# A change to a kernel

A Trainium2 kernel in Tile. Each change is traced through the code before it is run; then its result is given, and at the end why.

## The inputs

From the reference program:

~~~python
D_MODEL = 2048
BATCH = 1
SEQ = 256
DEPTH = 2
HEAD_DIM = 64
RWKV_HEADS = 12
ATTN_HEADS = 12
GMLP_GROUPS = 8
RWKV_WIDTH = RWKV_HEADS * HEAD_DIM
ATTN_WIDTH = ATTN_HEADS * HEAD_DIM
GMLP_WIDTH = GMLP_GROUPS * HEAD_DIM
MIX_WIDTH = RWKV_WIDTH + ATTN_WIDTH + GMLP_WIDTH
DECAY_LORA = 64
AICL_LORA = 64
GATE_LORA = 128
RWKV_COLS = 3 * RWKV_WIDTH + DECAY_LORA + AICL_LORA + GATE_LORA
ATTN_COLS = 3 * ATTN_WIDTH
GMLP_COLS = 2 * GMLP_WIDTH
IN_COLS = RWKV_COLS + ATTN_COLS + GMLP_COLS
DIL_PAIRS = ((128, 1), (512, 4), (2048, 16))
Q_BLOCK = 128
ROPE_THETA = 500000.0
ROT_DIM = HEAD_DIM // 4
GMLP_CHUNK = 128
D_FF = 5632
CONV_WIDTH = 3
NORM_EPS = 1e-6
GN_EPS = 1e-5
RWKV_LN_EPS = 64e-5
DECAY_SCALE = math.exp(-0.5)
NEG_INF = -1e30
kernel_name = "hybrid_rwkv7_dilated_attn_gmlp_trunk"
_drawn_inputs = setup_inputs
def setup_inputs(seed: int = 0) -> dict:
    key = jax.random.key(seed)
    keys = jax.random.split(key, 32)
    counter = [0]
    def nxt():
        kk = keys[counter[0]]
        counter[0] += 1
        return kk
    f32 = jnp.float32
    nrm = lambda shape, scale: scale * jax.random.normal(nxt(), shape, f32)
    gain = lambda shape: 1.0 + nrm(shape, 0.05)
    L, D = DEPTH, D_MODEL
    return {
        "x": jax.random.normal(nxt(), (BATCH, SEQ, D), f32),
        "positions": jnp.broadcast_to(jnp.arange(SEQ, dtype=jnp.int32), (BATCH, SEQ)),
        "norm_mix_pre": gain((L, D)),
        "norm_mix_post": gain((L, D)),
        "norm_ffn_pre": gain((L, D)),
        "norm_ffn_post": gain((L, D)),
        "w_in": nrm((L, D, IN_COLS), D ** -0.5),
        "rwkv_mu": jax.random.uniform(nxt(), (L, RWKV_COLS), f32),
        "rwkv_w0": nrm((L, RWKV_WIDTH), 1.0),
        "rwkv_w2": nrm((L, DECAY_LORA, RWKV_WIDTH), DECAY_LORA ** -0.5),
        "rwkv_a0": nrm((L, RWKV_WIDTH), 0.5),
        "rwkv_a2": nrm((L, AICL_LORA, RWKV_WIDTH), AICL_LORA ** -0.5),
        "rwkv_g2": nrm((L, GATE_LORA, RWKV_WIDTH), GATE_LORA ** -0.5),
        "rwkv_k_k": 0.85 + nrm((L, RWKV_WIDTH), 0.05),
        "rwkv_k_a": gain((L, RWKV_WIDTH)),
        "rwkv_r_k": nrm((L, RWKV_HEADS, HEAD_DIM), 0.1),
        "rwkv_ln_g": gain((L, RWKV_WIDTH)),
        "rwkv_ln_b": nrm((L, RWKV_WIDTH), 0.02),
        "attn_norm_g": gain((L, ATTN_WIDTH)),
        "gmlp_ln_g": gain((L, GMLP_WIDTH)),
        "gmlp_ln_b": nrm((L, GMLP_WIDTH), 0.02),
        "gmlp_ws": nrm((L, GMLP_GROUPS, GMLP_CHUNK, GMLP_CHUNK), GMLP_CHUNK ** -0.5),
        "gmlp_bs": 1.0 + nrm((L, GMLP_GROUPS, GMLP_CHUNK), 0.1),
        "gmlp_norm_g": gain((L, GMLP_WIDTH)),
        "w_out": nrm((L, MIX_WIDTH, D), MIX_WIDTH ** -0.5),
        "ffn_up": nrm((L, D, 2 * D_FF), D ** -0.5),
        "ffn_conv_w": nrm((L, CONV_WIDTH, 2 * D_FF), CONV_WIDTH ** -0.5),
        "ffn_conv_b": nrm((L, 2 * D_FF), 0.02),
        "ffn_down": nrm((L, D_FF, D), D_FF ** -0.5),
    }
def setup_inputs(seed=0):
    import zlib
    import numpy as np
    out = dict(_drawn_inputs(seed))
    spreads = {}
    factors = {'rwkv_k_k': 8.0, 'rwkv_ln_b': 5.201, 'gmlp_ln_g': 3.288, 'gmlp_ln_b': 8.0}
    for name, (base, spread) in spreads.items():
        noise = np.random.default_rng([zlib.crc32(name.encode()), seed]).standard_normal(out[name].shape)
        drawn = base * np.exp(spread * noise) if base else spread * noise
        out[name] = __import__('jax').numpy.asarray(drawn.astype(out[name].dtype))
    for name, factor in factors.items():
        out[name] = (out[name] * factor).astype(out[name].dtype)
    return out
~~~

## The kernel

This version passes the check below. Parts that the changes do not touch are left out, as marked.

~~~python
import math
from contextlib import ExitStack
import numpy as np
import concourse.bass as bass
import concourse.tile as tile
from concourse import mybir
from concourse._compat import with_exitstack
F32 = mybir.dt.float32
F32R = mybir.dt.float32r
F16 = mybir.dt.float16
BF16 = mybir.dt.bfloat16
I32 = mybir.dt.int32
U8 = mybir.dt.uint8
AF = mybir.ActivationFunctionType
ALU = mybir.AluOpType
AX = mybir.AxisListType
P = 128
D = 2048
S = 256
L = 2
HD = 64
RW = 768
AW = 768
GW = 512
NP = 6
RCOLS = 2560
ACOLS = 2304
GCOLS = 1024
DFF = 5632
NU = DFF // P
KT = D // P
GRP = 11
NORM_EPS = 1e-6
GN_EPS = 1e-5
LN_EPS = 64e-5
DECAY = math.exp(-0.5)
THETA = 500000.0
NEG = -1e30
OSHAPE = (128, 2, 2048)
PC = dict(npre=0, nffn=16, mu=32, a0=52, kk=58, ka=64, rk=70, an=76, gn=82, bs=86)
NPC = 94
NCV = 352
PR = dict(lng=0, lnb=768, glng=1536, glnb=2048, nmp=2560, nfp=4608)
NPR = 6656
CS = dict(ident=0, tri=128, lnc=258, ind=642, inv=644)
NCS = 652
LEVELS = [1, 2, 4, 8, 16, 32, 64]
@with_exitstack
def tile_trunk(ctx, tc, x_d, xt_d, pos_d, cst_d, lvl_d, pcol_d, pcv_d, prow_d,
               win_r, win_t, wo1, wo2, wup, wdn, w2_d, a2_d, g2_d, gws_d, out_d):
    nc = tc.nc
    V, A, G, T = nc.vector, nc.scalar, nc.gpsimd, nc.tensor
    PS = bass.MemoryType.PSUM
    NB, RB = 4, 3
    const = ctx.enter_context(tc.tile_pool(name="const", bufs=1))
    wp = ctx.enter_context(tc.tile_pool(name="wp", bufs=NB, side="right"))
    sm = ctx.enter_context(tc.tile_pool(name="sm", bufs=2))
    pmm = ctx.enter_context(tc.tile_pool(name="pmm", bufs=4, space=PS))
    pmx = ctx.enter_context(tc.tile_pool(name="pmx", bufs=4, space=PS))
    ctx.enter_context(tc.manual_schedule())
    def f(ap):
        return ap.bitcast(F32)
# ... lines 63 to 67 left out
    def emit_dma(upto=1 << 30):
        while st["dma"] < min(len(chunks), st["lo"] + RB, upto):
            w = st["dma"]
            src, n = chunks[w]
            raws[w] = wp.tile([P, 1024], F32, name="raw", bufs=RB)
            nc.sync.dma_start(raws[w][:, :n], src)
            st["dma"] += 1
    def emit_hi():
# ... lines 76 to 83 left out
        elif sum(v not in extra for v in range(st["done"], w)) < NB:
            hi = wp.tile([P, 1024], F32R, name="whi")
            lo = wp.tile([P, 1024], F32R, name="wlo")
# ... lines 87 to 93 left out
    def emit_lo():
        w = st["lo"]
        if w < st["hi"]:
            n = chunks[w][1]
            hi, lo = whl[w]
            V.tensor_tensor(lo[:, :n], raws.pop(w)[:, :n], f(hi[:, :n]), op=ALU.subtract)
            st["lo"] += 1
            emit_dma()
    def weight(ahead=0):
        while st["lo"] <= st["done"] + ahead:
            emit_hi()
            emit_lo()
        return whl[st["done"] + ahead]
    def mid():
        emit_hi()
        slot()
    def weight_done():
        del whl[st["done"]]
        st["done"] += 1
        emit_lo()
    def spawn(g):
        live.append(g)
    def slot():
        for g in list(live):
            try:
                next(g)
            except StopIteration:
                live.remove(g)
    def boost():
        emit_hi()
        emit_lo()
    def drain():
        while live:
            slot()
    def step(srcs, fn):
        chunks.extend(srcs)
        steps.append(fn)
    x = const.tile([P, 2, D], F32, name="x")
    cst = const.tile([P, NCS], F32, name="cst")
    pcols = [const.tile([P, NPC], F32, name=f"pcol{l}") for l in range(L)]
    nc.scalar.dma_start(pcols[0], pcol_d[0])
    ones = const.tile([P, 1], F32, name="ones")
    V.memset(ones, 1.0)
    A.copy(const.tile([P, 1], F32, name="table"), ones)
    pos_i = const.tile([P, 2], I32, name="pos_i")
    lvl = const.tile([P, 6, P], BF16, name="lvl")
    msk = const.tile([P, 2 * P], U8, name="msk")
# ... lines 141 to 144 left out
    warm = const.tile([P, 256], BF16, name="warm")
    V.memset(warm, 0.0)
    mhalf = const.tile([P, 24], F32, name="mhalf")
    G.memset(mhalf, -0.5)
    ident_h = const.tile([P, P], F16, name="ident_h")
    sin = const.tile([P, 16], F32, name="sin")
    cos = const.tile([P, 16], F32, name="cos")
    def setup(lvl8):
# ... lines 153 to 161 left out
        pos_f = const.tile([P, 2], F32, name="pos_f")
        V.tensor_copy(pos_f, pos_i)
        ang = const.tile([P, 16], F32, name="ang")
# ... lines 165 to 168 left out
        kr = const.tile([P, 16], F32, name="kr")
# ... lines 170 to 191 left out
    def rsqrt(out, ssq, scale, eps):
        n = ssq.shape[-1]
        t = sm.tile([P, 24], F32, name="rs_t")
        V.tensor_scalar(t[:, :n], ssq, scale, eps, op0=ALU.mult, op1=ALU.add)
        G.tensor_tensor(out, t[:, :n], mhalf[:, :n], op=ALU.pow)
    def sumsq(src, acc, n, junk=None):
        if junk is None:
            junk = pmx.tile([P, 512], F32, name="junk", tag="mx")[:, :n]
        A.activation(junk, src, AF.Square, accum_out=acc)
    both = {}
    def act_tile():
        t = const.tile([P, 2 * S], F32R, name="act", bufs=KT)
        ah, al = t[:, :S], t[:, S:]
        both[id(ah)] = t, ah
        return ah, al
    def t_block(src, gain):
        ps = pmx.tile([P, S], F32, name="ps_t", tag="mx")
        for i in range(2):
            T.transpose(ps[:, i * P:(i + 1) * P], src(i), ident)
        ah, al = act_tile()
        if gain is None:
            A.copy(ah, ps)
            V.tensor_tensor(al, ps, f(ah), op=ALU.subtract)
        else:
            A.activation(ah, ps, AF.Copy, scale=gain)
            V.scalar_tensor_tensor(al, ps, gain, f(ah), op0=ALU.mult, op1=ALU.subtract)
        return ah, al
    def big(n, name):
        return sm.tile([P, 2, ACOLS], F32, name=name, tag="big", bufs=1)[:, :, :n]
    rows_bc = {}
    ready = dict(banks=0)
    def take(n):
        while ready["banks"] + n > 4:
            slot()
        ready["banks"] += n
    def column(o, l):
        return pcols[l][:, o:o + 1]
    def split_hi(act, src, gain):
        ah, al = act_tile()
        A.activation(ah, src, AF.Copy, scale=gain)
        act.append((ah, al))
    def split_lo(act, kt, src, gain):
        ah, al = act[kt]
        V.scalar_tensor_tensor(al, src, gain, f(ah), op0=ALU.mult, op1=ALU.subtract)
    def keep_warm(n):
        ps = pmx.tile([P, 256], F32, name="ps_w0", tag="mx")
        for _ in range(2 * n):
            T.matmul(ps, warm[:, :P], warm, start=True, stop=True)
    def refresh(yg, yl, rs, c, i, on_dve=True, out=False):
        cc = slice(c * 512, (c + 1) * 512)
        y = yg[:, i, cc] if c < 3 else yl[i]
        if on_dve:
            V.scalar_tensor_tensor(x[:, i, cc], y, rs[i], x[:, i, cc], op0=ALU.mult, op1=ALU.add)
        else:
            A.activation(y, y, AF.Copy, scale=rs[i])
            G.tensor_tensor(x[:, i, cc], x[:, i, cc], y, op=ALU.add)
        if out:
            nc.sync.dma_start(out_d[:, i, cc], x[:, i, cc])
    class Wave:
        def __init__(self, tiles, act):
            self.tiles, self.act = tiles, act
            self.base = st["done"]
            self.outs = [t[1]()[:, :S] for t in tiles]
        def part(self, kts, high):
            for kt in kts:
                for e in range(2):
                    hi, lo = weight(self.base + (e if kt < 8 else 2 + e) - st["done"])
                    c = slice(kt % 8 * P, (kt % 8 + 1) * P)
                    ah, al = self.act[kt]
                    if high:
                        T.matmul(self.outs[e], hi[:, c], ah, start=kt == 0, stop=False)
                        T.matmul(self.outs[e], lo[:, c], ah, start=False, stop=False)
                    else:
                        T.matmul(self.outs[e], hi[:, c], al, start=False, stop=kt == 15)
        def done(self):
            for t, ps in zip(self.tiles, self.outs):
                t[2](ps)
    def wave_chunks(tiles, post_in):
        if hasattr(post_in, "room"):
            for q in post_in.rooms:
                extra[len(chunks) + q] = lambda q=q: post_in.room(q)
        chunks.extend((t[0][:, h * 1024:(h + 1) * 1024], 1024) for h in range(2) for t in tiles)
    def rows_of(ss, wait=4, pool=None):
        tot = ss
        if len(ss.shape) == 3:
            tot = sm.tile([P, 2], F32, name="sst")
            V.tensor_reduce(tot, ss, axis=AX.X, op=ALU.add)
        rstd = sm.tile([P, 2], F32, name="rstd")
        rsqrt(rstd, tot, 1.0 / D, NORM_EPS)
        def row():
            for _ in range(wait):
                yield
            ps = (pool or pmx).tile([P, S], F32, name="ps_b1", tag="mm" if pool else "mx")
            for i in range(2):
                T.transpose(ps[:, i * P:(i + 1) * P], rstd[:, i:i + 1].to_broadcast([P, P]), ident)
            bc = sm.tile([P, S], F32, name="bc", bufs=1)
            A.copy(bc, ps)
            rows_bc["rstd"], rows_bc["bc"] = rstd, bc
        spawn(row())
    def stat(ss, c, junk):
        for i in range(2):
            cc = slice(c * 512, (c + 1) * 512)
            sumsq(x[:, i, cc], ss[:, i, c:c + 1], 512, junk[:, i, cc])
    def opening(gain0, act, tiles):
        xt = sm.tile([P, KT, S], F32, name="xt", tag="big", bufs=1)
        def load(c):
            nc.sync.dma_start(xt[:, 4 * c:4 * c + 4], xt_d[:, 4 * c:4 * c + 4])
# ... lines 299 to 325 left out
        def stats():
# ... lines 327 to 334 left out
            ss = pmx.tile([P, 2], F32, name="ps_ss", tag="mx")
# ... lines 336 to 338 left out
            lvl8 = sm.tile([P, 8 * P], F32, name="lvl8", tag="big", bufs=1)
# ... lines 340 to 349 left out
    def boundary(l, gain0, act, post, tiles):
# ... lines 351 to 354 left out
        ss = sm.tile([P, 2, 4], F32, name="ss")
        banks = {}
        def update(c, i, on_dve=True):
            if i or c not in early:
                refresh(yg, yl, rs, c, i, on_dve)
        def tr(g, i):
            if i == 0:
                banks[g] = pmm.tile([P, 2, S], F32, name="ps_t", tag="mm")
            for q in range(2):
                kt = 2 * g + q
                T.transpose(banks[g][:, q, i * P:(i + 1) * P], x[:, i, kt * P:(kt + 1) * P], ident)
        def his(g, g_):
            for kt in range(2 * g, 2 * g_ + 2):
                split_hi(act, banks[kt // 2][:, kt % 2], column(PC[gain0] + kt, l))
        def los(g, g_):
            for kt in range(2 * g, 2 * g_ + 2):
                split_lo(act, kt, banks[kt // 2][:, kt % 2], column(PC[gain0] + kt, l))
# ... lines 372 to 433 left out
    def final(post):
        yg, yl, rs, (early, stats), close = post
        stats[1]()
        for c in (1, 2, 3, 0):
            refresh(yg, yl, rs, c, 1, c > 0, True)
        close()
# ... lines 440 to 458 left out
    def as_steps(src, off, act, k0, nk, n, after, tail=0, more=False, late=0, hold=False):
# ... lines 460 to 465 left out
        def mm(i, sub, hi, lo, k, kt):
            ah, al = act[k0 + kt]
            ps = box["ps"][i, sub.start]
            c = slice(k * n + sub.start, k * n + sub.stop)
            t = slice(i * P, (i + 1) * P)
            T.matmul(ps, ah[:, t], hi[:, c], start=kt == 0, stop=False)
            T.matmul(ps, ah[:, t], lo[:, c], start=False, stop=False)
            T.matmul(ps, al[:, t], hi[:, c], start=False, stop=kt == nk - 1)
        def alloc():
            take(late)
            box["ps"] = {(i, sub.start): pmm.tile([P, 512], F32, name="ps_as", tag="mm")[:, :sub.stop - sub.start]
                         for i, sub in blocks}
# ... lines 478 to 519 left out
    def add(items):
        for srcs, fn in items:
            step(srcs, fn)
    def mixing(l, post_in):
# ... lines 524 to 529 left out
        def col(nm, j=0):
            return pcol[:, PC[nm] + j:PC[nm] + j + 1]
        def tmp(nm, shape, bufs=2, dt=F32, tag=None):
            return env["mp"].tile(shape, dt, name=nm, tag=tag or nm, bufs=bufs)
        def rows(t, nm, *ap):
            nc.gpsimd.dma_start(t, bass.AP(tensor=prow_d.tensor, offset=prow_d.offset + l * NPR + nm,
                                           ap=[[0, P], *ap]))
            return t
        def start():
            boundary(l, "npre", act, post_in(), first)
            mp = env["mp"] = es.enter_context(tc.tile_pool(name=f"mp{l}", bufs=1))
            w2 = env["w2"] = mp.tile([P, 1024], F32, name="w2")
            queue = nc.scalar if l == 0 else nc.gpsimd
            queue.dma_start(w2[:65, :RW], w2_d[l])
            a2 = env["a2"] = mp.tile([P, 1024], F32, name="a2")[:, :RW]
            queue.dma_start(a2[64:128], a2_d[l])
            g2 = env["g2"] = mp.tile([P, RW], F32, name="g2")
            queue.dma_start(g2, g2_d[l])
            omm = env["omm"] = mp.tile([P, 20], F32, name="omm")
            G.tensor_scalar(omm, pcol[:, PC["mu"]:PC["mu"] + 20], -1.0, 1.0, op0=ALU.mult, op1=ALU.add)
            hka = env["hka"] = mp.tile([P, 2, NP], F32, name="hka")
            G.tensor_scalar(hka[:, 0], pcol[:, PC["ka"]:PC["ka"] + NP], 0.5, None, op0=ALU.mult)
            G.tensor_scalar(hka[:, 1], pcol[:, PC["ka"]:PC["ka"] + NP], -0.5, 1.0, op0=ALU.mult, op1=ALU.add)
            ha0 = env["ha0"] = mp.tile([P, NP], F32, name="ha0")
            G.tensor_scalar(ha0, pcol[:, PC["a0"]:PC["a0"] + NP], 0.5, None, op0=ALU.mult)
            rki = env["rki"] = mp.tile([P, NP, 2], F32, name="rki")
            G.tensor_tensor(rki, ind[:, None, :].to_broadcast([P, NP, 2]),
                            pcol[:, PC["rk"]:PC["rk"] + NP, None].to_broadcast([P, NP, 2]), op=ALU.mult)
            env["wa"] = mp.tile([P, S], F32, name="wa")
            env["glo"] = mp.tile([P, S], F32, name="glo")
            env["sig"] = mp.tile([P, 2, RW], F32, name="sig")
            env["vt"] = mp.tile([P, 2, RW], F32, name="vt")
            env["bon"] = mp.tile([P, 2, 12], F32, name="bon")
            spl = mp.tile([P, 20 * P], F32R, name="spl", tag="rows")
# ... lines 564 to 567 left out
            for nm, nb, shape in (("St", 2, [P, 2, HD]), ("A", 1, [P, 4, P]), ("Aqb", 2, [P, 4, P]),
                                  ("Aak", 2, [P, 4, P]), ("Aqk", 2, [P, 4, P])):
                for b in range(nb):
                    t = mp.tile(shape, F32, name=f"{nm}{b}", tag=nm, bufs=nb)
# ... lines 572 to 597 left out
        def rw(t, out, done=None, pool=None):
            def alloc():
                if pool is None:
                    take(1)
                return (pool or pmm).tile([P, 512], F32, name="ps_r", tag="mx" if pool else "mm")
            return (win_r[l, t], alloc,
                    lambda ps: spawn(shifted(ps, t, out, done, pool is None)))
        def rw_tile(t, out, done=None):
            src, alloc, after = rw(t, out, done)
            ws_step(src, act, alloc, after)
        def lora_w():
# ... lines 609 to 615 left out
            for i in range(2):
                for h in range(2):
                    ps = pmx.tile([P, 384], F32, name="ps_w", tag="mx")
# ... lines 619 to 624 left out
        def lora_g():
            glo = env["glo"]
            A.activation(glo, glo, AF.Tanh, scale=0.5)
            V.tensor_scalar(glo, glo, 0.5, 0.5, op0=ALU.mult, op1=ALU.add)
            yield
        def bc4(m):
            return m[:, None, :].to_broadcast([P, 4, P])
        def bc2(m):
            return m[:, None, :].to_broadcast([P, 2, P])
        mst, min_ = msk[:, 0:P], msk[:, P:2 * P]
        krv = {}
        def pair(j):
# ... lines 637 to 641 left out
            cs = pmx.tile([P, 2, 256], F32, name="ps_c", tag="mx")
            for c in range(2):
                T.matmul(cs[:, c, :129], sig[:, c, jc], tri, start=True, stop=True)
            EL = tmp("EL", [P, 2, 129])
            EN = tmp("EN", [P, 2, 129])
# ... lines 647 to 653 left out
            pa = pmx.tile([P, S], F32, name="ps_a", tag="mx")
            T.matmul(pa, a2[64:128, jc], wa[64:128], start=True, stop=True)
            pn = pmx.tile([P, 2, 2], F32, name="ps_n", tag="mx")
# ... lines 657 to 672 left out
            pb = pmx.tile([P, S], F32, name="ps_b", tag="mx")
            for c in range(2):
                T.transpose(pb[:, c * P:(c + 1) * P], rb[:, c].rearrange("p a b -> p (a b)"), ident)
            pv = pmx.tile([P, 2, P], F32, name="ps_v", tag="mx")
# ... lines 677 to 683 left out
            AR = tmp("AR", [P, 2, 2, P])
# ... lines 685 to 691 left out
            prk = pmx.tile([P, 2, 2], F32, name="ps_rk", tag="mx")
# ... lines 693 to 702 left out
            def high(src):
                for h in range(2):
                    A.copy(Sp[hs[h], h], src[hs[h]])
            def low(src):
                for h in range(2):
                    V.tensor_tensor(Sp[hs[1 - h], h], src[hs[h]], f(Sp[hs[h], h]), op=ALU.subtract)
            def products(ps):
                for h in range(2):
                    for c in range(2):
                        T.matmul(ps[h][:, c], Sp[:, h, c], Mv[:, h, c], start=True, stop=False)
                        T.matmul(ps[h][:, c], Sp[:, h, c], Lo[:, h, c], start=False, stop=True)
# ... lines 714 to 730 left out
            ps1 = [pmx.tile([P, 2, 2 * P], F32, name="ps_1", tag="mx") for _ in range(2)]
# ... lines 732 to 741 left out
            X = tmp("X", [P, 4, P], 2, F16)
            M = tmp("M", [P, 4, P], 3, F16, "MQ")
# ... lines 744 to 747 left out
            pk = pmx.tile([P, 2, P], F32, name="ps_k", tag="mx")
# ... lines 749 to 753 left out
            ps3 = [pmx.tile([P, 2, 2 * P], F32, name="ps_3", tag="mx") for _ in range(2)]
# ... lines 755 to 759 left out
            px = pmx.tile([P, 4, P], F32, name="ps_x", tag="mx")
# ... lines 761 to 763 left out
            M = tmp("M", [P, 4, P], 3, F16, "MQ")
# ... lines 765 to 767 left out
            def empty():
                q = tmp("Q", [P, 4, P], 3, F16, "MQ")
                G.memset(q, 0.0)
                return q
            Qn = empty()
            for b in range(1, 6):
                nb = LEVELS[b]
                def half(t, e, u=slice(0, 4)):
                    v = t[:, u].rearrange("p u (n e b) -> p u n e b", e=2, b=nb)[:, :, :, e]
                    return v.rearrange("p u n b -> p (u n) b")
                def unit(ps, u):
                    return ps[:, u:u + 1].rearrange("p u (n b) -> p (u n) b", b=nb)
                def whole(ps):
                    return ps.rearrange("p u (n b) -> p (u n) b", b=nb)
                pq = pmx.tile([P, 4, HD], F32, name="ps_q", tag="mx")
                Q = Qn
                for u in range(4):
                    T.matmul(unit(pq, u), M[:, u], half(X, 0, slice(u, u + 1)), start=True, stop=True)
                A.copy(half(Q, 0), whole(pq))
                if b < 5:
                    M = tmp("M", [P, 4, P], 3, F16, "MQ")
                    V.tensor_tensor(M, Ah, bc4(lvl[:, b + 1]), op=ALU.mult)
                yield
                pd = pmx.tile([P, 2, 4, HD], F32, name="ps_dx", tag="mx")
                for u in range(4):
                    T.matmul(unit(pd[:, 0], u), Tm[:, u], half(Q, 0, slice(u, u + 1)), start=True, stop=True)
                for u in range(4):
                    T.matmul(unit(pd[:, 1], u), Q[:, u], half(Tm, 1, slice(u, u + 1)), start=True, stop=True)
                V.tensor_tensor(half(X, 0), half(X, 0), whole(pd[:, 0]), op=ALU.subtract)
                V.tensor_tensor(half(Tm, 1), half(Tm, 1), whole(pd[:, 1]), op=ALU.subtract)
                if b < 5:
                    Qn = empty()
                yield
            up, dn = slice(0, HD), slice(HD, P)
            pq = pmx.tile([P, 4, P], F32, name="ps_q", tag="mx")
            for u in range(4):
                T.matmul(pq[dn, u, up], Ah[up, u, dn], X[up, u, up], start=True, stop=True)
            Q = tmp("Q", [P, 4, P], 3, F16, "MQ")
            A.copy(Q[dn, :, up], pq[dn, :, up])
            yield
            pd = pmx.tile([P, 4, P], F32, name="ps_dx", tag="mx")
            for u in range(4):
                T.matmul(pd[dn, u, up], Tm[dn, u, dn], Q[dn, u, up], start=True, stop=True)
                T.matmul(pd[up, u, up], Q[dn, u, up], Tm[dn, u, dn], start=True, stop=True)
            V.tensor_scalar(X[dn, :, up], pd[dn, :, up], -1.0, None, op0=ALU.mult)
            V.tensor_scalar(Tm[up, :, dn], pd[up, :, up], -1.0, None, op0=ALU.mult)
            yield
            px = pmx.tile([P, 4, P], F32, name="ps_x2", tag="mx")
            for u in range(4):
                T.matmul(px[:, u], Ah[:, u], X[:, u], start=True, stop=False)
                T.matmul(px[:, u], Al[:, u], X[:, u], start=False, stop=True)
            stage[j] = 2
            if j > 0:
                while not pair_done[j - 1]:
                    yield
            Xf = tmp("Xf", [P, 4, P], 1)
            R = tmp("R", [P, 4, P], 3, F16, "MQ")
            V.tensor_tensor(Xf, bc4(ident), X, op=ALU.subtract)
            V.tensor_tensor(R, Xf, px, op=ALU.subtract)
            yield
            px = pmx.tile([P, 4, P], F32, name="ps_x3", tag="mx")
            for u in range(4):
                T.matmul(px[:, u], R[:, u], Tm[:, u], start=True, stop=True)
            V.tensor_tensor(Xf, Tm, px, op=ALU.add)
            for c in range(2):
                vs = [vt[:, c, j * P + h * HD: j * P + (h + 1) * HD] for h in range(2)]
                pr = pmx.tile([P, 2, HD], F32, name="ps_rr", tag="mx")
                for h in range(2):
                    T.matmul(pr[:, h], Aak[:, 2 * h + c], vs[h], start=True, stop=True)
                Rr = tmp("Rr", [P, 2, HD], 1)
                if c:
                    ps = pmx.tile([P, 2, 2, HD], F32, name="ps_r2", tag="mx")
                    for q in range(2):
                        T.matmul(ps[:, q], AR[:, 1, q], St, start=True, stop=True)
                    A.copy(Rr, pr)
                    V.tensor_tensor(Rr, Rr, ps[:, 0], op=ALU.add)
                    A.copy(Y[:, c, jc], ps[:, 1].rearrange("p h d -> p (h d)"))
                else:
                    A.copy(Rr, pr)
                yield
                pu = pmx.tile([P, 2, HD], F32, name="ps_u", tag="mx")
                for h in range(2):
                    T.matmul(pu[:, h], Xf[:, 2 * h + c], Rr[:, h], start=True, stop=True)
                U = tmp("U", [P, 2, HD])
                A.mul(U, pu, -1.0)
                yield
                py = pmx.tile([P, 2, HD], F32, name="ps_y", tag="mx")
                for h in range(2):
                    T.matmul(py[:, h], Aqk[:, 2 * h + c], vs[h], start=True, stop=False)
                    T.matmul(py[:, h], Aqb[:, 2 * h + c], U[:, h], start=False, stop=True)
                if c == 0:
                    pst = pmx.tile([P, 2, HD], F32, name="ps_s", tag="mx")
                    T.matmul(pst, bk[:, 1], vt[:, 0, jc], start=True, stop=False)
                    T.matmul(pst, bk[:, 0], U, start=False, stop=True)
                py = py.rearrange("p h d -> p (h d)")
                if c:
                    V.tensor_tensor(Y[:, c, jc], Y[:, c, jc], py, op=ALU.add)
                else:
                    St = env["St", j % 2]
                    for h in range(2):
                        V.tensor_scalar(St[hs[h], h], pst[hs[h], h], fac[hs[h]], None, op0=ALU.mult)
                    A.copy(Y[:, c, jc], py)
                yield
            pair_done[j] = True
            if j % 3 == 2:
                yield from rwkv_post(j // 3)
        def rwkv_post(hf):
            prow = rows(tmp("lnr", [P, 2, 384], 1), PR["lng"] + hf * 384, [RW, 2], [1, 384])
            Y, vt, bon, glo, g2 = env["sig"], env["vt"], env["bon"], env["glo"], env["g2"]
            c = slice(hf * 384, (hf + 1) * 384)
            Yh = Y[:, :, c]
            Y4 = Yh.rearrange("p c (h d) -> p c h d", d=HD)
            def bc(ap):
                return ap.rearrange("p (c h) -> p c h", c=2)[:, :, :, None].to_broadcast([P, 2, 6, HD])
            mu = tmp("gmu", [P, 12])
            V.tensor_reduce(mu, Y4, axis=AX.X, op=ALU.add)
            V.tensor_scalar(mu, mu, 1.0 / HD, None, op0=ALU.mult)
            yield
            V.tensor_tensor(Y4, Y4, bc(mu), op=ALU.subtract)
            vh = vt[:, :, c]
            v4 = vh.rearrange("p c (h d) -> p c h d", d=HD)
            b4 = bon[:, :, hf * 6:(hf + 1) * 6][:, :, :, None].to_broadcast([P, 2, 6, HD])
            G.tensor_tensor(v4, v4, b4, op=ALU.mult)
            yield
            sqs = [pmx.tile([P, 512], F32, name="gsq", tag="mx")[:, :384] for i in range(2)]
            for i in range(2):
                A.activation(sqs[i], Yh[:, i], AF.Square)
            yield
            va = tmp("gva", [P, 12])
            for i in range(2):
                V.tensor_reduce(va[:, 6 * i:6 * i + 6], sqs[i].rearrange("p (h d) -> p h d", d=HD), axis=AX.X,
                                op=ALU.add)
            rsqrt(va, va, 1.0 / HD, LN_EPS)
            yield
            yield
            V.tensor_tensor(Y4, Y4, bc(va), op=ALU.mult)
            yield
            for q, (t, op) in enumerate(((Yh, ALU.mult), (vh, ALU.add))):
                for i in range(2):
                    G.tensor_tensor(t[:, i], t[:, i], prow[:, q], op=op)
                    yield
            yield
            V.tensor_tensor(Yh, Yh, vh, op=ALU.add)
            for i in range(2):
                yield
                ps = pmx.tile([P, 384], F32, name="ps_g", tag="mx")
                T.matmul(ps, glo[:, i * P:(i + 1) * P], g2[:, c], start=True, stop=True)
                V.tensor_tensor(Y[:, i, c], Y[:, i, c], ps, op=ALU.mult)
            yield
            env["post", hf] = True
        def rope():
            while not pair_done[NP - 2]:
                yield
            qkv = env["qkv"]
            t1, t2, t3 = (tmp(n, shape, tag=t)[:, :192].rearrange("p (h d) -> p h d", d=8)
                          for n, t, shape in (("ro1", "EL", [P, 258]), ("ro2", "EN", [P, 258]), ("ro3", "kk", [P, S])))
            for i in range(2):
                qk = qkv[:, i, :1536].rearrange("p (h d) -> p h d", d=HD)
                x1, x2 = qk[:, :, 0:8], qk[:, :, 8:16]
                cb = cos[:, i * 8:(i + 1) * 8][:, None, :].to_broadcast([P, 24, 8])
                sb = sin[:, i * 8:(i + 1) * 8][:, None, :].to_broadcast([P, 24, 8])
                G.tensor_tensor(t1, x1, sb, op=ALU.mult)
                G.tensor_tensor(t2, x2, sb, op=ALU.mult)
                yield
                G.tensor_tensor(t3, x2, cb, op=ALU.mult)
                G.tensor_tensor(x1, x1, cb, op=ALU.mult)
                yield
                G.tensor_tensor(x1, x1, t2, op=ALU.subtract)
                G.tensor_tensor(x2, t3, t1, op=ALU.add)
                yield
            env["roped"] = True
        def attention():
            while not all(pair_done) or not env.get("roped"):
                yield
            qkv = env["qkv"]
            env["o"] = o_ = [tmp(f"o_{q}", [P, 2, 256], tag=t) for q, t in enumerate(("Aak", "Aak", "Aqk"))]
            lsum = tmp("lsum", [P, 2, 12], 1)
            sc_ = [tmp("sc", [P, 4, P], n_, tag=t)[:, :3] for t, n_ in (("Aqb", 2), ("Aqb", 2), ("A", 1))]
            pT_ = [tmp("pT", [P, 4, P], n_, tag=t)[:, :3] for t, n_ in (("Aqk", 2), ("Xf", 1))]
            def head_pair(j):
                qT = tmp("qT", [P, 2, S], tag="AR")
                pss = [pmx.tile([P, S], F32, name="ps_qt", tag="mx") for _ in range(2)]
                for s in range(2):
                    for i in range(2):
                        T.transpose(pss[s][:, i * P:(i + 1) * P],
                                    qkv[:, i, s * 768 + j * P: s * 768 + (j + 1) * P], ident)
                    A.copy(qT[:, s], pss[s])
                yield
                ps = [pmx.tile([P, 3, P], F32, name="ps_sc", tag="mx") for _ in range(2)]
                hh = [slice(h * HD, (h + 1) * HD) for h in range(2)]
                for h in range(2):
                    T.matmul(ps[h][:, 0], qT[hh[h], 0, :P], qT[hh[h], 1, :P], start=True, stop=True)
                for h in range(2):
                    T.matmul(ps[h][:, 1:], qT[hh[h], 0, P:], qT[hh[h], 1], start=True, stop=True)
                scs, mxs = [], []
                for h in range(2):
                    sc = sc_[(2 * j + h) % 3]
                    V.scalar_tensor_tensor(sc, ps[h], HD ** -0.5, lnc, op0=ALU.mult, op1=ALU.add)
                    mx = tmp("mx", [P, 2], 4)
                    V.tensor_reduce(mx[:, 0:1], sc[:, 0], axis=AX.X, op=ALU.max, negate=True)
                    V.tensor_reduce(mx[:, 1:2], sc[:, 1:], axis=AX.XY, op=ALU.max, negate=True)
                    scs.append(sc)
                    mxs.append(mx)
                yield
                for h in range(2):
                    for i in range(2):
                        q = scs[h][:, 1:] if i else scs[h][:, 0]
                        A.activation(q, q, AF.Exp, bias=mxs[h][:, i:i + 1],
                                     accum_out=lsum[:, i, 2 * j + h:2 * j + h + 1])
                yield
                pTs = []
                for h in range(2):
                    pt = pmx.tile([P, 3, P], F32, name="ps_pt", tag="mx")
                    for q in range(3):
                        T.transpose(pt[:, q], scs[h][:, q], ident)
                    pT = pT_[h]
                    V.tensor_copy(pT, pt)
                    pTs.append(pT)
                yield
                po = pmx.tile([P, 2, 2, HD], F32, name="ps_o", tag="mx")
                for h in range(2):
                    vs = [qkv[:, c, 1536 + j * P + h * HD:1536 + j * P + (h + 1) * HD] for c in range(2)]
                    T.matmul(po[:, 0, h], pTs[h][:, 0], vs[0], start=True, stop=True)
                    T.matmul(po[:, 1, h], pTs[h][:, 1], vs[0], start=True, stop=False)
                    T.matmul(po[:, 1, h], pTs[h][:, 2], vs[1], start=False, stop=True)
                A.copy(o_[j // 2][:, :, j % 2 * P:(j % 2 + 1) * P], po.rearrange("p i h d -> p i (h d)"))
            gens = [head_pair(j) for j in range(NP)]
            run = []
            n = 0
            while gens or run:
                if gens and len(run) < 2 and n % 2 == 0:
                    run.append(gens.pop(0))
                n += 1
                for g in list(run):
                    try:
                        next(g)
                    except StopIteration:
                        run.remove(g)
                yield
            V.reciprocal(lsum, lsum)
            ss = tmp("oss", [P, 2, 3], 1)
            for q in range(3):
                o4 = o_[q].rearrange("p c (h d) -> p c h d", d=HD)
                G.tensor_tensor(o4, o4, lsum[:, :, 4 * q:4 * q + 4, None].to_broadcast([P, 2, 4, HD]), op=ALU.mult)
            yield
            for q in range(3):
                for i in range(2):
                    sumsq(o_[q][:, i], ss[:, i, q:q + 1], 256)
            yield
            rs = tmp("ors", [P, 2], 1)
            V.tensor_reduce(rs, ss, axis=AX.X, op=ALU.add)
            rsqrt(rs, rs, 1.0 / AW, NORM_EPS)
            yield
            for q in range(3):
                for i in range(2):
                    V.tensor_scalar(o_[q][:, i], o_[q][:, i], rs[:, i:i + 1], None, op0=ALU.mult)
            env["attn"] = True
        def gmlp():
            zu, vv = env["zu"], env["zv"]
            prow = rows(env["zrow"], PR["glng"], [1, 2 * GW])
            gws = tmp("gws", [P, 8, P], 1, tag="w2")
            nc.gpsimd.dma_start(gws, gws_d[l])
            G.affine_select(gws, gws, pattern=[[0, 8], [1, P]], compare_op=ALU.is_ge, fill=0.0,
                            base=0, channel_multiplier=-1)
            v4 = vv.rearrange("p c (g d) -> p c g d", d=HD)
            def bc(ap):
                return ap.rearrange("p (c h) -> p c h", c=2)[:, :, :, None].to_broadcast([P, 2, 8, HD])
            def rb_(nm):
                o = dict(glng=0, glnb=GW)[nm]
                return prow[:, o:o + GW]
            mu = tmp("gmu2", [P, 16], 1)
            V.tensor_reduce(mu, v4, axis=AX.X, op=ALU.add)
            V.tensor_scalar(mu, mu, 1.0 / HD, None, op0=ALU.mult)
            yield
            V.tensor_tensor(v4, v4, bc(mu), op=ALU.subtract)
            yield
            va = tmp("gva2", [P, 16], 1)
            sqs = [pmx.tile([P, 512], F32, name="gsq2", tag="mx") for i in range(2)]
            for i in range(2):
                A.activation(sqs[i], vv[:, i], AF.Square)
            yield
            for i in range(2):
                V.tensor_reduce(va[:, 8 * i:8 * i + 8], sqs[i].rearrange("p (h d) -> p h d", d=HD), axis=AX.X,
                                op=ALU.add)
            rsqrt(va, va, 1.0 / HD, GN_EPS)
            yield
            yield
            V.tensor_tensor(v4, v4, bc(va), op=ALU.mult)
            yield
            for nm, op in (("glng", ALU.mult), ("glnb", ALU.add)):
                for i in range(2):
                    G.tensor_tensor(vv[:, i], vv[:, i], rb_(nm), op=op)
                    yield
            yield
            for b in range(2):
                ps = pmx.tile([P, 4, 2, HD], F32, name="ps_gm", tag="mx")
                for q in range(4):
                    g = b * 4 + q
                    T.matmul(ps[:, q], gws[:, g], vv[:, :, g * HD:(g + 1) * HD], start=True, stop=True)
                for q in range(4):
                    g = b * 4 + q
                    for i in range(2):
                        u = zu[i][:, g * HD:(g + 1) * HD]
                        V.scalar_tensor_tensor(u, ps[:, q, i], col("bs", g), u, op0=ALU.add, op1=ALU.mult)
                yield
            ss = tmp("gss", [P, 2], 1)
            for i in range(2):
                sumsq(zu[i], ss[:, i:i + 1], GW)
            yield
            rsqrt(ss, ss, 1.0 / GW, NORM_EPS)
            yield
            for i in range(2):
                V.tensor_scalar(zu[i], zu[i], ss[:, i:i + 1], None, op0=ALU.mult)
            yield
            env["gmlp"] = True
        first = [rw(0, lambda: env["wa"], lora_w, pmx), rw(1, lambda: env["glo"], lora_g, pmx)]
        wave_chunks(first, post_in)
        steps.append(start)
        spans = [(0, 512), (512, 512), (1024, 512), (1536, 512), (2048, 256), (2304, 512), (2816, 512)]
        def evac_span(a, n):
            def after(i, ps):
                def g():
                    if i:
                        yield
                    while a == ACOLS and not all(pair_done):
                        yield
                    rs = rows_bc["rstd"][:, i:i + 1]
                    if a == 0 and i == 0:
                        env["qkv"] = big(ACOLS, "qkv")
                    if a < ACOLS:
                        A.activation(env["qkv"][:, i, a:a + n], ps, AF.Copy, scale=rs)
                    elif a == ACOLS:
                        if i == 0:
                            zu = tmp("zu", [P, 20 * P], 1, tag="rows")
                            env["zu"], env["zrow"] = [zu[:, :GW], zu[:, GW:2 * GW]], zu[:, 2 * GW:4 * GW]
                        A.activation(env["zu"][i], ps, AF.Gelu_apprx_tanh, scale=rs)
                    else:
                        if i == 0:
                            env["zv"] = tmp("zv", [P, 2, GW], 1, tag="a2")
                        A.activation(env["zv"][:, i], ps, AF.Gelu_apprx_tanh, scale=rs)
                    ready["banks"] -= 1
                    yield
                    if i and a + n == 1536:
                        yield from rope()
                    if i and a + n == ACOLS:
                        yield from attention()
                    if i and a + n == ACOLS + GCOLS:
                        yield from gmlp()
                spawn(g())
            return after
        others = []
        for a, n in spans:
            others += as_steps(win_t[l], a * KT, act, 0, KT, n, evac_span(a, n), late=2)
        def outk(j, which):
            def out():
                if (j >= 2 and not pair_done[j - 2]) or len(krv.get(j, [])) < which:
                    return None
                krv.setdefault(j, []).append(tmp("krv"[which], [P, S]))
                return krv[j][-1]
            return out
        SP_ = 4
        for j in range(NP):
            rw_tile(2 + j, outk(j, 0))
            rw_tile(8 + j, outk(j, 1))
            rw_tile(14 + j, outk(j, 2), lambda j=j: pair(j))
            if j < NP - 1:
                add(others[:SP_])
                del others[:SP_]
        add(others)
        ssq = {}
        def pre1():
            while not all(pair_done):
                slot()
            while not env.get("post", None) and not (env.get(("post", 0)) and env.get(("post", 1))):
                slot()
            Y = env["sig"]
            for j in range(NP):
                yact.append(t_block(lambda i: Y[:, i, j * P:(j + 1) * P], None))
        def pre1b():
            while not env.get("attn"):
                slot()
            for j in range(NP):
                yact.append(t_block(lambda i: env["o"][j // 2][:, i, j % 2 * P:(j % 2 + 1) * P], col("an", j)))
            env["yacc"] = big(D, "yacc")
        def pre2():
            while not env.get("gmlp"):
                slot()
            for j in range(4):
                yact.append(t_block(lambda i: env["zu"][i][:, j * P:(j + 1) * P], col("gn", j)))
            env["gated"] = True
            env["grow"] = rows(tmp("gmp", [P, D], 1, tag="rows"), PR["nmp"], [1, D])
            env["ssq"] = sm.tile([P, 2, 5], F32, name="ssq", bufs=1)
            env["spare"] = lambda: tmp("yl", [P, 512], tag="Aqb")
        def evac1(n):
            def after(i, ps):
                A.copy(env["yacc"][:, i, n * 512:(n + 1) * 512], ps)
            return after
        step([], pre1)
        step([], pre1b)
        for n in range(4):
            add(as_steps(wo1[l], n * 6144, yact, 0, 12, 512, evac1(n)))
        step([], pre2)
        def get(nm):
            return lambda: env[nm]
        for n in range(4):
            add(as_steps(wo2[l], n * 2048, yact, 12, 4, 512, evac_last(n, get("yacc"), get("ssq"), get("grow"), env, ()),
                         tail=2 * (n == 3), more=n >= 1, hold=n == 2))
        def room(q):
            if not env.get("gated"):
                return None
            if q == 1:
                return [tmp("xw", [P, 1024], dt=F32R, bufs=1, tag=t) for t in ("w2", "a2")]
            return [tmp("xw", [P, 2 * RW], dt=F32R, bufs=1, tag=t)[:, :1024] for t in ("sig", "vt")]
        def finish():
            drain()
            return env["yacc"], env["yl"], env["rs"], env["fin"], es.close
        finish.room, finish.rooms = room, (1, 2)
        return finish
    def evac_last(n, yacc, ssq, grow, env, early, out=False):
        def after(i, ps, sub=slice(0, 512)):
            c = slice(n * 512 + sub.start, n * 512 + sub.stop)
            q = n + (sub.start > 0)
            ya, ss = yacc()[:, i, c], ssq()[:, i]
            V.tensor_tensor(ya, ya, ps, op=ALU.add)
            sumsq(ya, ss[:, q:q + 1], sub.stop - sub.start)
            if n < 3:
                G.tensor_tensor(ya, ya, grow()[:, c], op=ALU.mult)
                return
            if q == 3 + i:
                yl = env["spare"]()
                env.setdefault("yl", []).append(yl)
                c = slice(n * 512, (n + 1) * 512)
                (V if early or i else G).tensor_tensor(yl, yacc()[:, i, c], grow()[:, c], op=ALU.mult)
            if i == 0:
                head = env["head"] = sm.tile([P, 2], F32, name="head")
                V.tensor_reduce(head, ssq()[:, :, :3], axis=AX.X, op=ALU.add)
                V.tensor_scalar(head, head, D * NORM_EPS, None, op0=ALU.add)
            head = env["head"][:, i:i + 1]
            if q == 3 and i == 1 and not early:
                env["fin"][1][0]()
            if q == 4:
                V.tensor_tensor(head, head, ss[:, 3:4], op=ALU.add)
            if q == 3 + i:
                rs = sm.tile([P, 1], F32, name=f"rstd2_{i}")
                env.setdefault("rs", []).append(rs)
                def stats():
                    t = sm.tile([P, 24], F32, name="rs_t")[:, :1]
                    V.tensor_scalar(t, ss[:, q:q + 1], head, 1.0 / D, op0=ALU.add, op1=ALU.mult)
                    G.tensor_tensor(rs, t, mhalf[:, :1], op=ALU.pow)
                env.setdefault("fin", (early, []))[1].append(stats)
                if i == 0:
                    if early:
                        stats()
                    else:
                        emit_lo()
                    emit_hi()
                    for c in early:
                        refresh(yacc(), env["yl"], env["rs"], c, 0, c != 2, out)
        return after
    def ffn(l, post_in):
        pcol = pcols[l]
        env = {}
        act = []
        es = ExitStack()
        ng = NU // GRP
        groups = {}
        def cw(tap, t):
            return env["pcv"][:, tap * 88 + t:tap * 88 + t + 1]
        def cb(t):
            return cw(3, t)
        def start():
            boundary(l, "nffn", act, post_in(), first)
            fp = env["fp"] = es.enter_context(tc.tile_pool(name=f"fp{l}", bufs=1))
            env["pcv"] = fp.tile([P, NCV], F32, name="pcv")
            nc.gpsimd.dma_start(env["pcv"], pcv_d[l])
            env["grow"] = fp.tile([P, D], F32, name="growf")
            nc.gpsimd.dma_start(env["grow"], bass.AP(tensor=prow_d.tensor,
                                                     offset=prow_d.offset + l * NPR + PR["nfp"],
                                                     ap=[[0, P], [1, D]]))
            fp.tile([P, 144], F32, name="gapf")
            env["yacc"] = big(D, "yaccf")
            env["ssq"] = sm.tile([P, 2, 5], F32, name="ssq", bufs=1)
            env["spare"] = lambda: fp.tile([P, 512], F32, name="yl", tag="pu", bufs=2)
        def conv(u, ps):
            g, q = divmod(u, GRP)
            fp = env["fp"]
            if q == 0:
                groups[g] = [fp.tile([P, GRP, S], F32R, name=n, bufs=2) for n in ("hh", "hl")]
            hh, hl = groups[g]
            while "bc" not in rows_bc:
                yield
            p = fp.tile([P, 2, S], F32, name="pu", bufs=2)
            if isinstance(ps, list):
                for e in range(2):
# ... lines 1262 to 1272 left out
            for e in range(2):
                c = fp.tile([P, S], F32, name=f"cv{e}", bufs=2)
# ... lines 1275 to 1291 left out
        def unit(u):
            box = {}
            def alloc(e):
                box[e] = pmx.tile([P, 512], F32, name="ps_up", tag="mx")
                return box[e]
            return [(wup[l, 2 * u], lambda: alloc(0), lambda ps: spawn(conv(u, box))),
                    (wup[l, 2 * u + 1], lambda: alloc(1), lambda ps: box.update(done=True))]
        def up(g):
            for q in range(1 if g == 0 else 0, GRP):
                for src, alloc, after in unit(g * GRP + q):
                    ws_step(src, act, alloc, after)
        pss = []
        def alloc0():
            pss.append(pmx.tile([P, 512], F32, name="ps_up", tag="mx")[:, :S])
            return pss[-1]
# ... lines 1307 to 1311 left out
            def pre():
                if g == ng - 1:
                    drain()
                hh, hl = groups[g]
                hk.extend((hh[:, k], hl[:, k]) for k in range(GRP))
            step([], pre)
            for n in range(4):
                def after(i, ps, n=n):
                    ya = env["yacc"][:, i, n * 512:(n + 1) * 512]
                    if g == 0:
                        A.copy(ya, ps)
                    else:
                        V.tensor_tensor(ya, ya, ps, op=ALU.add)
# ... lines 1325 to 1334 left out
        def room(q):
            return [env["fp"].tile([P, 1024], F32R, name=n, bufs=3) for n in ("xhi", "xlo")] if "fp" in env else None
        def finish():
            drain()
            return env["yacc"], env["yl"], env["rs"], env["fin"], es.close
# ... lines 1340 to 1380 left out
    def cols(a):
        return a.reshape(a.shape[0], -1, P).transpose(0, 2, 1)
# ... lines 1383 to 1394 left out
    def ws(w):
        n = w.shape[2] // P
        return np.ascontiguousarray(w.reshape(L, KT, P, n, P).transpose(0, 3, 2, 1, 4)).reshape(L, n, P, KT * P)
    def kt_block(w):
        return w.reshape(L, -1, P, w.shape[2]).transpose(0, 2, 1, 3).reshape(L, P, -1)
# ... lines 1400 to 1417 left out
_ORDER = ["x", "xt", "pos", "cst", "lvl", "pcol", "pcv", "prow", "win_r", "win_t", "wo1", "wo2", "wup", "wdn",
          "w2", "a2", "g2", "gws"]
def kernel(**inputs):
# ... lines 1421 to 1425 left out
    for name in _ORDER:
        a = np.ascontiguousarray(r[name])
        arrays[f"in_{name}_dram"] = a
        args.append(nc.dram_tensor(f"in_{name}_dram", a.shape, mybir.dt.from_np(a.dtype), kind="ExternalInput").ap())
    args.append(nc.dram_tensor("out_0_dram", OSHAPE, F32, kind="ExternalOutput").ap())
# ... lines 1431 to 1435 left out
~~~

## The check

Each version is built for the chip and then run in the instruction-level simulator with its race detector on. The run must end, and the outputs must be finite and agree with the reference within bounds. A version can fail by a data race, a semaphore race, a deadlock, NaN or inf, wrong values, a read of memory that it has not written, or a refusal by the build. The simulator fills memory that was never written with NaN and refuses most reads of bytes that still belong to an earlier tile. Tile gives a tile its slot at its first write; tiles of one tag take their slots in the order in which the code first writes them, while other ready work may be reordered; a deadlock over slots is found when the kernel is built. The race detector takes semaphore waits and drains, with what follows from them, as order. Queue order serves between TensorE's matmuls and transposes, except in the row-tile case below; on another engine it does not order a compute instruction's write after an earlier compute instruction's read, whatever the distance. It also counts as data races, when nothing orders them, two engines on one PSUM bank and 32-partition quadrant, reads included; two matmuls from different row tiles of one tiling mode into one bank and quadrant; and two Pool instructions in which different Q7 cores both read or both write the same 16 partitions, the cores being counted from each operand's start partition. A wait on an engine's compute instruction covers its earlier compute instructions. Most reads of SBUF or PSUM bytes last written under another tensor's name are refused, padding included.

## Change 1, to the kernel above

~~~diff
--- before.py
+++ after.py
@@ -975,6 +975,7 @@
                         A.activation(q, q, AF.Exp, bias=mxs[h][:, i:i + 1],
                                      accum_out=lsum[:, i, 2 * j + h:2 * j + h + 1])
                 yield
+                yield
                 pTs = []
                 for h in range(2):
                     pt = pmx.tile([P, 3, P], F32, name="ps_pt", tag="mx")
@@ -1058,7 +1059,8 @@
                 for i in range(2):
                     G.tensor_tensor(vv[:, i], vv[:, i], rb_(nm), op=op)
                     yield
-            yield
+            for _ in range(6):
+                yield
             for b in range(2):
                 ps = pmx.tile([P, 4, 2, HD], F32, name="ps_gm", tag="mx")
                 for q in range(4):
~~~

### Trace

1. The diff, hunk by hunk.
 - Hunk 1 adds a second `yield` in `head_pair`, between the `AF.Exp` activations on `scs[h]` and the `ps_pt` transposes that read `scs[h]`. It touches the fixed `sc_` tiles (tags Aqb, Aqb, A), the `pT_` tiles, `qT` (tag AR) and the order of the `mx` banks.
 - Hunk 2 replaces one `yield` in `gmlp` with six, between the Pool gain/bias operations on `vv` and the `ps_gm` matmuls. No tile, shape or index changes.

2. The stages of one `head_pair` are counted first. Before the change: S0 (qT), S1 (scores into `sc`), S2 (Exp), S3 (transposes, `pT`), S4 (`po`). After it: S0, S1, S2, an empty stage, S3, S4.
 - The driver starts a pair `if gens and len(run) < 2 and n % 2 == 0`, then steps `run` in list order, older pair first.

3. Which tiles hold the scores? `sc = sc_[(2 * j + h) % 3]`. These three tiles are allocated once in `attention`, so they are reused by index and never get a new slot.
 - j=0: sc_[0], sc_[1]
 - j=1: sc_[2], sc_[0]
 - j=2: sc_[1], sc_[2]
 - j=3: sc_[0], sc_[1]
 - j=4: sc_[2], sc_[0]
 - j=5: sc_[1], sc_[2]

4. First trips, old schedule. j=0 runs S0 to S4 at n=0..4, and j=1 starts at n=2. At n=3 j=0 is stepped first, and its S3 transposes sc_[0]; then j=1's S1 writes sc_[0] for h=1. The read precedes the overwrite within one trip, so the old rotation of three was just enough.

5. First trips, new schedule. j=0: S0@0, S1@1, S2@2, empty@3, S3@4, S4@5. j=1: S0@2, S1@3, S2@4, empty@5, S3@6, S4@7.
 - Is sc_[0] overwritten before j=0 reads it? At n=3 j=0 does nothing, and j=1 runs `V.scalar_tensor_tensor(sc, ps[h], HD ** -0.5, lnc, ...)` with h=1 into sc_[0].
 - At n=4 j=0 is stepped first and runs `T.transpose(pt[:, q], scs[h][:, q], ident)` with h=0 on sc_[0]. It therefore reads j=1's raw scores, before j=1's own Exp later in n=4. This fault is followed in step 8.

6. Middle and last trips. At n=4 `run` has two entries, so j=2 starts at n=6.
 - j=2's S1@7 writes sc_[1], sc_[2]; j=1's S3@6 had already read sc_[2], sc_[0], so this pair of pairs is clean.
 - j=3 starts at n=8. Its S1@9 writes sc_[1] for h=1, and j=2's S3@10 reads sc_[1] for h=0. The fault recurs.
 - j=5 starts at n=14. Its S1@15 writes sc_[1] and sc_[2], and j=4's S3@16 reads sc_[2] for h=0. The fault recurs. Heads 0, 4 and 8 are hit.

7. Is this a race instead? The accesses are on named tiles in program order, and Tile generates the semaphores between Vector writes, ScalarE Exp and TensorE reads in that order. The order is enforced, only it is the wrong one. The bytes are written under the same tile, so no stale-tile read arises either.

8. What values follow? The raw scores are `ps * HD**-0.5 + lnc`. `lnc` is filled in an unprinted part (`shape_constants`), but it is the only masking before Exp, and `NEG = -1e30` is defined as the mask constant; a causal diagonal block then holds about -1e30 in its masked entries.
 - The transpose and `V.tensor_copy(pT, pt)` keep these finite. `po` sums them against `vs`, giving magnitudes near 1e30 to 1e31. The `lsum` factor divides by a sum of exponentials of modest size.
 - `sumsq(o_[q][:, i], ...)` then squares to about 1e60. The Trainium skill states that ScalarE computes in FP32 internally, whose maximum is about 3.4e38, so `junk` and `ss` become inf.
 - Afterwards `rsqrt` of inf gives 0 and `o_` rows become 0, so the final output could be finite though wrong. The inf appears on the way before that.

9. Remaining places. `pT_[h]` is written by j=0 at n=4, read at n=5, and rewritten by j=1 at n=6: closed by those trip numbers. `qT` is last read in S1, and j=2's S0@6 follows j=0's S1@1. No `mx` tile is held across the added yield, because `ps` is consumed by S1 and `pt` is allocated after it.

10. Hunk 2. `ps_gm` is allocated after the six yields, so no bank is held over them. `pre2` loops `while not env.get("gmlp"): slot()`, which keeps stepping the generator until it ends; the delay blocks nothing.

11. Weighing. The overwrite of sc_[0] is fixed by the generator order and certain on every schedule. The masked raw scores overflow in the square first, which forecasts inf on the way. Plain wrong values are the alternative if only the outputs are judged or if the unseen mask is milder.

Verdict before the run: it produces NaN or inf (chance of passing: 3 in 100).

### Result

The version produced NaN or inf.

~~~text
NonfiniteError: dt.float32@o_0_3943_set:[[512, 128], [1, 256]]_acted has 8128 nonfinite elements, 24.8046875%
~~~

## Trying a fix

Steps 5 and 8 found it. The message's `o_0` view, 128 by 256, is squared by `sumsq`; 8128 is 127 rows times head 0's 64 columns, only row 127 being unmasked. Starting pairs three trips apart restores read-before-write without a fourth score tile.

~~~diff
--- before.py
+++ after.py
@@ -997,5 +997,5 @@
             n = 0
             while gens or run:
-                if gens and len(run) < 2 and n % 2 == 0:
+                if gens and len(run) < 2 and n % 3 == 0:
                     run.append(gens.pop(0))
                 n += 1
~~~

Pair j now starts at trip 3j, so its transposes run at 3j+4, where pair j+1 writes its scores afterwards, the older pair being stepped first. This holds for all six pairs. `pT_` is read at 3j+5 and rewritten at 3j+7. No tile or byte is added. Attention ends one trip later, at 20; the remaining risk is an `mx` bank order that differs beside `gmlp`, where two `gsq2` and two score banks still make four. Chance of passing: 90 in 100.

The patched version passed the check.

The run confirms the cure: with starts three trips apart, each pair's transposes precede the next pair's score writes in the code. The patched version was not run on a chip. It keeps both hunks. Pairs that started two trips apart now share three trips instead of four, and those that started four apart share three instead of two. The six yields in `gmlp` passed together with the patch. That only row 127 is unmasked rests on the left-out filling of `lnc`.

## Why change 1 failed

The deciding rule is in the code: three score tiles, rotated by `sc = sc_[(2 * j + h) % 3]`, suffice only while the older pair reads no later than the trip in which the younger one overwrites. Before the change both fell in one trip for the pairs that started two trips apart, and `for g in list(run)` steps the older pair first. A chip would be harmed too, since the instructions themselves come in the wrong order; not run there.

The trace in hindsight. Steps 3 to 6 decided it: the index rotation and the trip numbers, which a recount confirms, with heads 0, 4 and 8 hit. In `o_0`, which holds heads 0 to 3, only head 0 is hit, which fits the message's count.

Step 8 rested on the left-out filling of `lnc`; the count supports its masked diagonal, and the nonfinite squares support its overflow. Its forecast that the final output "could be finite though wrong" was not put to a run. Step 10 closed the six yields in `gmlp`; the patched version keeps them and passed. The trace named no second fault, and the passing run showed none.

To carry over. When a stage is added to a generator that shares index-rotated tiles with a staggered peer, recount the trip in which each tile is last read against the trip in which the peer overwrites it.
